# A change to a kernel

A Trainium2 kernel in Tile. Each change is traced through the code before it is run; then its result is given, and at the end why.

## The inputs

From the reference program:

~~~python
D_MODEL = 1024
BATCH = 1
SEQ = 512
DEPTH = 2
CHUNK = 64
N_MEM = 256
D_MIX = D_MODEL
D_A = D_MIX // 2
D_B = D_MIX - D_A
HGRN_KDIM = 128
HGRN_HEADS = D_A // HGRN_KDIM
HGRN_VDIM = D_A // HGRN_HEADS
POOL_WINDOWS = (2, 4, 8, 16)
POOL_GROUPS = len(POOL_WINDOWS)
POOL_CH = D_B // POOL_GROUPS
D_IN = 4 * D_A + D_B
D_FF = ((8 * D_MODEL // 3) + 127) // 128 * 128
XA_HEADS = 4
XA_HEAD_DIM = D_MODEL // XA_HEADS
EPS = 1e-6
kernel_name = 'hymba_hgrn2_pool_macaron_memxattn'
_drawn_inputs = setup_inputs
def setup_inputs(seed: int = 0) -> dict:
    key = jax.random.key(seed)
    ks = jax.random.split(key, 24)
    f32 = jnp.float32
    def nrm(k, shape, scale):
        return jax.random.normal(k, shape, f32) * scale
    def gain(k, shape):
        return 1.0 + 0.1 * jax.random.normal(k, shape, f32)
    L, D, F = DEPTH, D_MODEL, D_FF
    return {
        'x': nrm(ks[0], (BATCH, SEQ, D), 1.0),
        'mem': nrm(ks[1], (BATCH, N_MEM, D), 1.0),
        'ffn1_norm': gain(ks[2], (L, D)),
        'ffn1_w1': nrm(ks[3], (L, D, F), D ** -0.5),
        'ffn1_w3': nrm(ks[4], (L, D, F), D ** -0.5),
        'ffn1_w2': nrm(ks[5], (L, F, D), F ** -0.5),
        'mix_norm': gain(ks[6], (L, D)),
        'w_in': nrm(ks[7], (L, D, D_IN), D ** -0.5),
        'lb_logits': nrm(ks[8], (L, D_A), 1.0),
        'hgrn_norm': gain(ks[9], (L, D_A)),
        'pool_w': nrm(ks[10], (L, POOL_GROUPS, POOL_CH, POOL_CH), POOL_CH ** -0.5),
        'pool_scale': gain(ks[11], (L, D_B)),
        'w_out': nrm(ks[12], (L, D_MIX, D), D_MIX ** -0.5),
        'xa_norm': gain(ks[13], (L, D)),
        'mem_norm': gain(ks[14], (L, D)),
        'xa_wq': nrm(ks[15], (L, D, D), D ** -0.5),
        'xa_wkv': nrm(ks[16], (L, D, 2 * D), D ** -0.5),
        'xa_wo': nrm(ks[17], (L, D, D), D ** -0.5),
        'ffn2_norm': gain(ks[18], (L, D)),
        'ffn2_w1': nrm(ks[19], (L, D, F), D ** -0.5),
        'ffn2_w3': nrm(ks[20], (L, D, F), D ** -0.5),
        'ffn2_w2': nrm(ks[21], (L, F, D), F ** -0.5),
        'final_norm': gain(ks[22], (D,)),
    }
def setup_inputs(seed=0):
    import zlib
    import numpy as np
    out = dict(_drawn_inputs(seed))
    spreads = {}
    factors = {'xa_norm': 4.622, 'mem_norm': 3.164}
    for name, (base, spread) in spreads.items():
        noise = np.random.default_rng([zlib.crc32(name.encode()), seed]).standard_normal(out[name].shape)
        drawn = base * np.exp(spread * noise) if base else spread * noise
        out[name] = __import__('jax').numpy.asarray(drawn.astype(out[name].dtype))
    for name, factor in factors.items():
        out[name] = (out[name] * factor).astype(out[name].dtype)
    return out
~~~

## The kernel

This version passes the check below. Parts that the changes do not touch are left out, as marked.

~~~python
from contextlib import ExitStack
import concourse.bass as bass
import concourse.tile as tile
from concourse import mybir
from concourse._compat import with_exitstack
F32 = mybir.dt.float32
F32R = mybir.dt.float32r
I32 = mybir.dt.int32
AF = mybir.ActivationFunctionType
ALU = mybir.AluOpType
AX = mybir.AxisListType
P = 128
D = 1024
T = 512
M = 256
L = 2
NK = D // P
NT = T // P
DA = 512
H = 4
FF = 2816
NJ = FF // P
EPS = 1e-6
# ... lines 24 to 31 left out
VROW = {}
# ... lines 33 to 37 left out
def trunk_kernel(ctx: ExitStack, tc: tile.TileContext, ap: dict, out: bass.AP):
    nc = tc.nc
    pe, act, dve, pool = nc.tensor, nc.scalar, nc.vector, nc.gpsimd
    const = ctx.enter_context(tc.tile_pool(name="const", bufs=1))
    sp = ctx.enter_context(tc.tile_pool(name="sp", bufs=SLOTS))
    tp = ctx.enter_context(tc.tile_pool(name="tp", bufs=2))
    sm = ctx.enter_context(tc.tile_pool(name="sm", bufs=3))
    pacc = ctx.enter_context(tc.tile_pool(name="pacc", bufs=4, space=bass.MemoryType.PSUM))
    pp = ctx.enter_context(tc.tile_pool(name="pp", bufs=4, space=bass.MemoryType.PSUM))
    def acc_tile():
        return pacc.tile([P, 512], F32, tag="acc", name="acc")
    def ps_tile():
        return pp.tile([P, 512], F32, tag="ps", name="ps")
# ... lines 51 to 55 left out
    def split(hi, lo, src, scale=None):
# ... lines 57 to 62 left out
    def mm3(o, a, b, start, stop, more=False):
        pe.matmul(o, a[0], b[0], start=start, stop=False, skip_group_check=more)
        pe.matmul(o, a[0], b[1], start=False, stop=False, skip_group_check=more)
        pe.matmul(o, a[1], b[0], start=False, stop=stop, skip_group_check=more)
    class Weights:
        SPLIT, LOAD = 5, 7
# ... lines 69 to 80 left out
        def ahead(self, i, n):
# ... lines 82 to 86 left out
        def load(self, i):
            if i in self.raw or i in self.hl:
                return
            if len(self.src[i]) == 2:
                c1, c2 = self.src[i]
                s1, t1 = s_tile([P, NK, P], F32, "wsum"), s_tile([P, NK, P], F32, "raw")
# ... lines 93 to 100 left out
            src, a, b = self.src[i]
            t = s_tile([P, 1024], F32, "raw")
            tv = t[:, :a * b].rearrange("p (a b) -> p a b", b=b)
            nc.sync.dma_start(tv, src)
            self.raw[i] = t
        def cut(self, i):
# ... lines 107 to 110 left out
            if len(self.src[i]) == 2:
# ... lines 112 to 117 left out
                yield
                h1, l1 = pair()
                split(h1, l1, s1)
                yield
                s2 = s_tile([P, 1024], F32, "wsum")
                dve.tensor_tensor(s2[:, :512], s1[:, 512:], a11, op=ALU.add)
                dve.tensor_tensor(s2[:, 512:], s2[:, :512], a12, op=ALU.add)
                yield
                h2, l2 = pair()
                split(h2, l2, s2)
                yield
# ... lines 129 to 133 left out
                yield
                return
            _, a, b = self.src[i]
            hi, lo = s_tile([P, 1024], F32R, "whi"), s_tile([P, 1024], F32R, "wlo")
            n = a * b
            split(hi[:, :n], lo[:, :n], raw[:, :n])
            self.hl[i] = tuple(t[:, :n].rearrange("p (a b) -> p a b", b=b) for t in (hi, lo))
            yield
        def step(self):
            while self.todo:
                if next(self.todo[0], self) is self:
                    self.todo.pop(0)
                else:
                    return
        def half(self, i, c, what):
            src, a, b = self.src[i]
            if i not in self.raw:
                self.raw[i] = s_tile([P, 1024], F32, "raw")
                self.hl[i] = tuple(s_tile([P, NK, P], F32R, x) for x in ("whi", "wlo"))
            t = self.raw[i].rearrange("p (a b) -> p a b", b=b)[:, 4 * c:4 * c + 4]
            if what == "load":
                nc.sync.dma_start(t, src[:, 4 * c:4 * c + 4])
            else:
                hi, lo = self.hl[i]
                split(hi[:, 4 * c:4 * c + 4], lo[:, 4 * c:4 * c + 4], t)
                if c:
                    self.raw.pop(i)
        def next(self):
            i = self.at
            self.at += 1
            while self.todo:
                self.step()
            block = len(self.src[i]) == 2
            near = any(len(x) == 2 for x in self.src[i:i + 4])
            ahead = [*self.ahead(i, 4 if near else self.SPLIT)]
            if i + 3 == len(self.src) - 1:
                ahead.append(i + 3)
            for j in ahead:
                if j not in self.hl:
                    self.todo.append(self.cut(j))
                    if not block or j == i:
                        while self.todo:
                            self.step()
            for j in self.ahead(i, self.LOAD):
                self.load(j)
            return self.hl.pop(i)
    def groups(nk, order=None):
# ... lines 181 to 186 stand in the diff
        for w1, w3, w2 in (("ffn1_w1", "ffn1_w3", "ffn1_w2"), ("ffn2_w1", "ffn2_w3", "ffn2_w2")):
            for lo, hi in PARTS:
                for j in range(lo, hi):
                    if j < PLAIN[2 * l + (w1 == "ffn2_w1")]:
                        wts.cols(ap[w1][l], j)
                        wts.cols(ap[w3][l], j)
                    elif j % 2 == 0:
                        wts.block(ap[w1][l], j)
                        wts.block(ap[w3][l], j)
                if hi == NJ and w1 == "ffn2_w1" and l == L - 1:
                    for k in [*range(lo, hi)] * 2:
                        wts.rows(ap[w2][l], k, 1, 0, D)
                else:
                    wts.project(ap[w2][l][lo * P:hi * P, :], hi - lo)
            if w1 == "ffn1_w1":
                for c in (4, 5, 6, 7, 0, 1, 2, 3, 12, 13, 14, 15):
                    wts.cols(ap["w_in"][l], c)
                for k in range(0, NK, 2):
                    wts.rows(ap["w_in_v"][l], k, 2, 0, DA)
                for g in POOL_ORDER:
                    wts.cols(ap["w_in"][l], 16 + g)
                wts.project(ap["w_out"][l], NK, MIX_OUT)
                for c in range(NK):
                    wts.cols(ap["xa_wk"][l], c)
                for c in range(NK):
                    wts.cols(ap["xa_wq"][l], c)
                for k in range(NK):
                    wts.rows(ap["xa_wv"][l], k, 1, 0, D)
                wts.project(ap["xa_wo"][l], NK)
    xall = const.tile([P, NK, T], F32, name="xall")
    xT = [xall[:, d] for d in range(NK)]
    vec = const.tile([P, NV], F32, name="vec")
    nc.scalar.dma_start(vec, ap["vec"])
    for c, ce, half in ((0, 1, 0), (1, 2, None), (2, 4, 1), (4, 6, None), (6, 8, None)):
        nc.sync.dma_start(xall[:, c:ce], ap["x"][:, c:ce])
        if half is not None:
            wts.half(0, half, "load")
            wts.half(1, half, "load")
    fixed = const.tile([P, P + 16 + 64 * len(MASKS)], F32, name="fixed")
    nc.sync.dma_start(fixed, ap["fixed"])
    ident = fixed[:, :P]
# ... lines 228 to 234 left out
    act.copy(ones_r, ones)
    nhalf = const.tile([P, 4], F32, name="nhalf")
    pool.memset(nhalf, -0.5)
# ... lines 238 to 240 left out
    lbt = const.tile([P, L, H], F32, name="lbt")
    olb = const.tile([P, L, H], F32, name="olb")
    def lower_bounds():
        at = VROW["lb_logits"]
        lg = [vec[:, at + l * H:at + (l + 1) * H] for l in range(L)]
        lmx = sm.tile([P, H], F32, tag="lmx", name="lmx", bufs=1)
        le = sm.tile([P, L, H], F32, tag="le", name="le", bufs=1)
        lsum = sm.tile([P, H], F32, tag="lsum", name="lsum", bufs=1)
# ... lines 249 to 252 left out
        dve.tensor_tensor(lsum, le[:, 0], le[:, 1], op=ALU.add)
# ... lines 254 to 257 left out
        dve.tensor_tensor(lsum, le[:, 0], le[:, 1], op=ALU.add)
        dve.tensor_tensor(lbt[:, 1], lsum, le[:, 0], op=ALU.subtract)
        dve.tensor_scalar(olb, lbt, -1.0, 1.0, op0=ALU.mult, op1=ALU.add)
    memr = const.tile([P, M], F32, name="memr")
    def prepare_mem():
        mr = [s_tile([P, D], F32, "mraw") for _ in range(2)]
        for i in range(2):
            nc.sync.dma_start(mr[i], ap["mem"][i * P:(i + 1) * P, :])
        yield
        mss = sm.tile([P, 2], F32, tag="mss", name="mss", bufs=1)
# ... lines 268 to 276 left out
    def col_rsqrt(sq, inv, tag, tile=acc_tile):
        ps = tile()
# ... lines 279 to 282 left out
        col = sm.tile([P, NT], F32, tag=tag, name=tag)
        pool.tensor_tensor(col, v, nhalf, op=ALU.pow)
        return col
    def diagonals(col, n=NT):
# ... lines 287 to 300 left out
    class Norm:
        def __init__(self, gain, l, row=True, late=2, rest=2, far=4):
# ... lines 303 to 309 left out
        def add(self, d):
            self.part(d)
            self.square(d)
        def part(self, d):
            hi, lo = h_pair()
# ... lines 315 to 320 left out
                s = tp.tile([P, T], F32, tag="sq", name="sq", bufs=4)
# ... lines 322 to 331 left out
        def tick(self):
            self.ticks += 1
            if self.ticks == self.late:
                self.col = col_rsqrt(self.sq, 1.0 / D, "rcol")
                if self.row:
                    self.dg = diagonals(self.col)
            if self.ticks == self.late + self.rest and self.row:
                pr = col_to_row(self.dg)
                self.r = tp.tile([P, T], F32, tag="rrow", name="rrow", bufs=1)
                act.copy(self.r, pr)
                for fn in self.waiting:
                    fn()
# ... lines 344 to 348 left out
    def project(nk, parts, f, after, order=None, tiles=(ps_tile, acc_tile), between=()):
        gs = groups(nk, order)
        between = list(between)
        late = []
        for half in range(2):
            accs = [tiles[half]() for _ in range(4)]
            for gi, g in enumerate(gs):
                whl = wts.next()
                n = len(g)
                last = gi == len(gs) - 1
# ... lines 359 to 377 left out
    def col_matmul(ps, parts, n=T, tick=None):
        whl = wts.next()
        for k in range(NK):
            mm3(ps[:, :n], (whl[0][:, k, :], whl[1][:, k, :]), parts[k], start=k == 0, stop=k == NK - 1)
            if tick and k % 2:
                tick()
    HT = T // 2
    class Pairs:
# ... lines 386 to 390 left out
        def operands(self):
# ... lines 392 to 399 left out
            def cut(f, ts):
                hi, lo = self.b[f]
# ... lines 402 to 406 left out
            def sums(fn, a, b):
                t = s_tile([P, 4, HT], F32, "bsum")
                for i in range(2):
                    fn(t[:, 2 * i:2 * i + 2], a[i], b[i])
                return t
# ... lines 412 to 423 left out
            t1 = sums(less, b11, b12)
# ... lines 425 to 439 left out
            t3 = sums(less, b22, b12)
# ... lines 441 to 446 left out
        def product(self, ps, a, b, start):
            a, b = self.w[a], self.b[b]
            for k in range(4):
                mm3(ps[:, :HT], (a[0][:, k], a[1][:, k]), (b[0][:, k], b[1][:, k]), start=start and k == 0, stop=k == 3,
                    more=not start)
# ... lines 452 to 494 left out
    class Gate:
        def __init__(self):
            self.t = [tp.tile([P, T], F32, tag="gate", name="gate", bufs=4) for _ in range(2)]
        def add(self, i, half, ps, t):
            o = self.t[i][:, half * HT:(half + 1) * HT]
            dve.tensor_tensor(o, ps[:, :HT], t, op=ALU.add)
            if half:
                o = self.t[0] if i == 0 else o
                act.activation(o, o, AF.Silu, scale=-1.0 if i else 1.0)
        def done(self, ps):
            act.activation(self.t[1][:, :HT], ps[:, :HT], AF.Silu, scale=-1.0)
    class Up:
# ... lines 507 to 509 left out
            self.t = [tp.tile([P, T], F32, tag="up", name="up", bufs=3) for _ in range(2)]
        def add(self, i, half, ps, t):
            o = self.t[i][:, half * HT:(half + 1) * HT]
            dve.tensor_tensor(o, ps[:, :HT], t, op=ALU.add)
            if i:
                dve.scalar_tensor_tensor(o, o, -1.0, self.gate.t[1][:, HT:], op0=ALU.mult, op1=ALU.mult)
            elif half:
                dve.tensor_tensor(self.t[0], self.t[0], self.gate.t[0], op=ALU.mult)
                split(self.a[0][0], self.a[0][1], self.t[0])
# ... lines 519 to 521 left out
    def ffn(norm, plain, after, start=None, between=None):
# ... lines 523 to 532 left out
        for lo, hi in PARTS:
            a = []
            for j in range(lo, hi):
                if j >= plain:
                    ahl = s_tile([P, 2, T], F32R, "ahl")
                    a.append((ahl[:, 0], ahl[:, 1]))
                    if j % 2:
                        gate = Gate()
# ... lines 541 to 550 left out
                t1 = tp.tile([P, T], F32, tag="gate", name="t1", bufs=4)
# ... lines 552 to 556 left out
                if p3 is None:
                    p3 = ps_tile()
                    col_matmul(p3, norm.h, tick=norm.tick)
                t3 = tp.tile([P, T], F32, tag="up", name="t3", bufs=3)
                ahl = s_tile([P, 2, T], F32R, "ahl")
                def right(p3=p3, t1=t1, t3=t3, ahl=ahl):
                    dve.tensor_tensor(t3, p3, norm.r, op=ALU.mult)
                    pool.tensor_tensor(t3, t1, t3, op=ALU.mult)
                    split(ahl[:, 0], ahl[:, 1], t3)
# ... lines 566 to 568 left out
            for _ in operands:
                pass
            pairs.close()
            if hi == NJ and after is None:
                return a
            project(hi - lo, a, 0.5, after if hi == NJ else (lambda d: None), tiles=(acc_tile, ps_tile),
                    between=[lambda: next(between, None)] * 8 if between and hi == NJ else ())
    def mix(l, norm, mem, after):
        f = [s_tile([P, 2, T], F32, "f") for _ in range(2)]
        kg = [s_tile([P, 2, T], F32, "kg") for _ in range(2)]
        q = [s_tile([P, 2, T], F32, "q") for _ in range(2)]
        qf = [s_tile([P, 2, T], F32, "qf") for _ in range(2)]
        atd = [s_tile([P, 2, NT, P], F32, "atd") for _ in range(2)]
        pw = s_tile([P, 4, P], F32, "pw")
        nc.sync.dma_start(pw, ap["pool_w"][l])
        for h in range(H):
            ps = ps_tile()
            col_matmul(ps, norm.h, tick=norm.tick)
            def forget(h=h, ps=ps):
                z = tp.tile([P, T], F32, tag="gate", name="z", bufs=4)
                sn = tp.tile([P, T], F32, tag="up", name="sn", bufs=3)
                dve.tensor_tensor(z, ps, norm.r, op=ALU.mult)
                act.activation(sn, z, AF.Sigmoid, scale=-1.0)
                act.activation(z, z, AF.Sigmoid)
                dve.tensor_scalar(f[h // 2][:, h % 2], z, olb[:, l, h:h + 1], lbt[:, l, h:h + 1], op0=ALU.mult, op1=ALU.add)
                dve.tensor_scalar(kg[h // 2][:, h % 2], sn, olb[:, l, h:h + 1], None, op0=ALU.mult)
            norm.then(forget)
        r = norm.r
        for h in range(H):
            ps = ps_tile()
            col_matmul(ps, norm.h)
            dve.tensor_tensor(q[h // 2][:, h % 2], ps, r, op=ALU.mult)
            pool.tensor_tensor(qf[h // 2][:, h % 2], q[h // 2][:, h % 2], f[h // 2][:, h % 2], op=ALU.mult)
        last = []
        def products(a, b):
            t = tp.tile([P, T], F32, tag="sq", name="qk", bufs=4)
            hl = s_tile([P, 2, T], F32R, "qkp")
            pool.tensor_tensor(t if len(a.shape) == 2 else t.rearrange("p (h n) -> p h n", h=2), a, b, op=ALU.mult)
            split(hl[:, 0], hl[:, 1], t)
            return hl
# ... lines 609 to 611 left out
        def place(g, m, rows):
            o = atd[g].rearrange("p h i (b e j) -> p (h i) b e j", e=2, j=m)[:, :, :, 1, :]
            src = rows.rearrange("p (x b j) -> p x b j", x=2 * NT, j=m)
            mk = masks[m].rearrange("p (o b j) -> p o b j", o=1, j=m).broadcast_to([P, 2 * NT, 64 // m, m])
            dve.copy_predicated(o, mk, src)
        keys = [None, None]
        def first_halves(g, m):
            keys[g] = tp.tile([P, T], F32, tag="sq", name="keys", bufs=4)
            src = kg[g].rearrange("p h (b e j) -> p h b e j", e=2, j=m)[:, :, :, 0, :]
            if m > 4:
                act.copy(keys[g].rearrange("p (h b j) -> p h b j", h=2, j=m), src)
                return
            for hh in range(2):
                dst = keys[g][:, hh * HT:(hh + 1) * HT].rearrange("p (i j b) -> p i b j", i=NT, j=m)
                act.copy(dst, src[:, hh].rearrange("p (i b) j -> p i b j", i=NT))
        spreads = [s_tile([P, 2, T], F32, "spread") for _ in range(2)]
        for t in spreads:
            pool.memset(t, 0.0)
        spread = {m: spreads[i % 2] for i, m in enumerate((2, 4, 8, 16))}
        packed = [None]
        def dense(g, m):
            ps = ps_tile()
            for hh in range(2):
                for i in range(NT):
                    c = hh * HT + i * 64
                    b = qf[g][:, hh, i * P:(i + 1) * P].rearrange("p (b e j) -> p b e j", e=2, j=m)[:, :, 1, :]
                    pe.matmul(ps[0:64, c:c + 64], keys[g][:, c:c + 64], b, start=True, stop=True)
            if m == 32:
# ... lines 640 to 646 stand in the diff
            act.copy(packed[0][:, g], ps[0:64])
            if g == 1:
                n = max(m, 64 // m)
                for x in range(64 // n):
                    rows = slice(x, P, 2 * m) if m <= 4 else slice(2 * m * x, 2 * m * x + m)
                    nc.scalar.dma_start(spread[m][rows], packed[0][x * n:(x + 1) * n])
        def levels():
            tot = f
            odd = [qf[g].rearrange("p h (n e) -> p h n e", e=2)[:, :, :, 1] for g in range(2)]
            even = [kg[g].rearrange("p h (n e) -> p h n e", e=2)[:, :, :, 0] for g in range(2)]
            near = [[products(q[g][:, hh], kg[g][:, hh]) for hh in range(2)] + [products(odd[g], even[g])] for g in range(2)]
            yield
# ... lines 659 to 664 stand in the diff
                            ps = ps_tile()
                            column_sums(ps, near[g][hh])
                            dve.tensor_tensor(atd[g][:, hh], ps.rearrange("p (i t) -> p i t", t=P),
                                              ident.rearrange("p (o t) -> p o t", o=1).broadcast_to([P, NT, P]), op=ALU.mult)
                            yield
# ... lines 670 to 686 stand in the diff
                    tx = tot[g].rearrange("p h (b e) -> p (h b) e", e=2)
                    dve.tensor_tensor(kv[:, :, 0, :], kv[:, :, 0, :], tx[:, :, 1:2].broadcast_to([P, 2 * nb, m]), op=ALU.mult)
                    dve.tensor_tensor(qv[:, :, 1, :], qv[:, :, 1, :], tx[:, :, 0:1].broadcast_to([P, 2 * nb, m]), op=ALU.mult)
                    nt_ = s_tile([P, 2, nb], F32, "tot") if m == 1 else sm.tile([P, 2, nb], F32, tag=f"tot{m}", name="tot", bufs=2)
                    dve.tensor_tensor(nt_, tv[:, :, :, 0], tv[:, :, :, 1], op=ALU.mult)
# ... lines 692 to 748 stand in the diff
            wh, wl = wts.next()
            for e in range(2):
                k = 2 * k2 + e
                for i in range(NT):
# ... lines 753 to 759 stand in the diff
        pts = {}
# ... lines 761 to 767 stand in the diff
            dve.tensor_tensor(u[:, 16:], ps, r, op=ALU.mult)
            src, dst, w_ = u, sa, 1
            while w_ < win:
                pool.tensor_tensor(dst[:, 16:], src[:, 16:], src[:, 16 - w_:16 + T - w_], op=ALU.add)
                src, dst = dst, (sb if dst is sa else sa)
                w_ *= 2
            pt = tp.tile([P, T], F32, tag="gate" if g % 2 else "up", name="pt", bufs=4 if g % 2 else 3)
            dve.scalar_tensor_tensor(pt, src[:, 16:], 1.0 / win, u[:, 16:], op0=ALU.mult, op1=ALU.subtract)
# ... lines 776 to 782 stand in the diff
            hi, lo = h_pair()
            split(hi, lo, ps, scale=vcol("pool_scale", l, g))
            parts[4 + g] = (hi, lo)
        o = [None] * H
        def read(h):
            g, hh = h // 2, h % 2
            ps = ps_tile()
            for i in range(NT):
                sl = slice(i * P, (i + 1) * P)
                pe.matmul(ps[:, sl], atd[g][:, hh, i], v[i // 2][:, i % 2, h * P:(h + 1) * P], start=True, stop=i == 0)
                if i:
                    pe.matmul(ps[:, sl], qf[g][:, hh, sl], st[g][:, hh, i - 1], start=False, stop=True)
            sq = tp.tile([P, T], F32, tag="sq", name="osq", bufs=4)
            act.activation(sq, ps, AF.Square)
            ss = sm.tile([P, NT], F32, tag="oss", name="oss")
            dve.reduce_sum(ss, sq.rearrange("p (i d) -> p i d", d=P), axis=AX.X)
            dve.tensor_scalar(ss, ss, 1.0 / P, EPS, op0=ALU.mult, op1=ALU.add)
            col = sm.tile([P, NT], F32, tag="ocol", name="ocol")
            pool.tensor_tensor(col, ss, nhalf, op=ALU.pow)
            o[h] = tp.tile([P, T], F32, tag="gate" if h % 2 else "up", name="o", bufs=4 if h % 2 else 3)
            dve.tensor_tensor(o[h].rearrange("p (i d) -> p i d", d=P), ps.rearrange("p (i d) -> p i d", d=P),
                              col.rearrange("p (i o) -> p i o", o=1).broadcast_to([P, NT, P]), op=ALU.mult)
        def emit(h):
            ps = ps_tile()
            for i in range(NT):
                pe.transpose(ps[:, i * P:(i + 1) * P], o[h][:, i * P:(i + 1) * P], ident)
            t = tp.tile([P, T], F32, tag="sq", name="og", bufs=4)
            dve.scalar_tensor_tensor(t, ps, vcol("hgrn_norm", l, h), sg[h // 2][:, h % 2], op0=ALU.mult, op1=ALU.mult)
# ... lines 811 to 817 stand in the diff
        for k2 in range(NK // 2):
            mt = s_tile([P, 2, M], F32, "mt")
            nc.sync.dma_start(mt, ap["memT"][:, 2 * k2:2 * k2 + 2])
            yield
            dve.tensor_tensor(mt, mt, memr.rearrange("p (o m) -> p o m", o=1).broadcast_to([P, 2, M]), op=ALU.mult)
            t = s_tile([P, 2, 2, M], F32R, "mn")
            for e in range(2):
                k = 2 * k2 + e
                split(t[:, 0, e], t[:, 1, e], mt[:, e], scale=vcol("mem_norm", l, k))
                mn.append((t[:, 0, e], t[:, 1, e]))
            yield
    def xattn(l, norm, mn, after):
        kT = []
        for c in range(NK):
            ps = ps_tile()
            col_matmul(ps, mn, n=M)
            if c % 2 == 0:
                t = s_tile([P, 2, 2, M], F32R, "kT")
            split(t[:, 0, c % 2], t[:, 1, c % 2], ps[:, :M])
            kT.append((t[:, 0, c % 2], t[:, 1, c % 2]))
            if c % 3 == 2:
                norm.tick()
        qT = []
        for c in range(NK):
            ps = ps_tile()
            col_matmul(ps, norm.h)
            t = s_tile([P, 2, T], F32R, "qT")
            split(t[:, 0], t[:, 1], ps)
            qT.append((t[:, 0], t[:, 1]))
        sr = sm.tile([P, NT], F32, tag="sr", name="sr", bufs=2)
        dve.tensor_scalar(sr, norm.col, XSCALE, None, op0=ALU.mult)
        pr = []
        for i in range(NT):
            sl = slice(i * P, (i + 1) * P)
            pi = s_tile([P, XH, M], F32, "p")
            mx = sm.tile([P, XH], F32, tag="mx", name="mx")
            su = sm.tile([P, XH], F32, tag="su", name="su")
            for hp_ in range(2):
                ps = ps_tile()
                for hh in range(2):
                    h = 2 * hp_ + hh
                    for c in range(2):
                        x = qT[2 * h + c]
                        mm3(ps[:, hh * M:(hh + 1) * M], (x[0][:, sl], x[1][:, sl]), kT[2 * h + c], start=c == 0, stop=c == 1)
# ... lines 862 to 864 left out
                for hh in range(2):
                    h = 2 * hp_ + hh
                    act.activation(pi[:, h], ps[:, hh * M:(hh + 1) * M], AF.Exp, bias=mx[:, h:h + 1], scale=sr[:, i:i + 1],
                                   accum_out=su[:, h:h + 1])
# ... lines 869 to 872 left out
        v = [(s_tile([P, D], F32R, "vh"), s_tile([P, D], F32R, "vl")) for _ in range(2)]
        accs = [acc_tile() for _ in range(4)]
        for k in range(NK):
            wh, wl = wts.next()
            last = k == NK - 1
            for hf in range(2):
                cs = slice(hf * 512, (hf + 1) * 512)
                for i in range(2):
                    sl = slice(i * P, (i + 1) * P)
                    mm3(accs[2 * hf + i], (mn[k][0][:, sl], mn[k][1][:, sl]), (wh[:, 0, cs], wl[:, 0, cs]),
                        start=k == 0, stop=last)
                    if last:
                        split(v[i][0][:, cs], v[i][1][:, cs], accs[2 * hf + i])
        parts = []
        pT = {}
        def turn(h):
            pT[h] = []
            for mc in range(2):
                ps = ps_tile()
                for i in range(NT):
                    pe.transpose(ps[:, i * P:(i + 1) * P], pr[i][:, h, mc * P:(mc + 1) * P], ident)
                t = s_tile([P, 2, T], F32R, "pT")
                split(t[:, 0], t[:, 1], ps)
                pT[h].append((t[:, 0], t[:, 1]))
        def read(h):
            for dc in range(2):
                ps = acc_tile()
                cs = slice(h * 256 + dc * P, h * 256 + (dc + 1) * P)
                for mc in range(2):
                    mm3(ps, (v[mc][0][:, cs], v[mc][1][:, cs]), pT[h][mc], start=mc == 0, stop=mc == 1)
                hi, lo = h_pair()
                split(hi, lo, ps)
                parts.append((hi, lo))
        turn(0), turn(1), read(0), turn(2), read(1), turn(3), read(2), read(3)
        project(NK, parts, 1.0, after)
    def finish(a):
        n = len(a)
# ... lines 910 to 971 stand in the diff
        if d < 4:
            wts.half(d % 2, d // 2, "split")
# ... lines 974 to 990 stand in the diff
        mem = prepare_mem()
        next(mem)
        yield
        yield
        lower_bounds()
        yield
        yield from mem
    for l in range(L):
        nxt = Norm("mix_norm", l)
        if l == 0:
            ffn(norm, PLAIN[0], nxt.add, start=begin, between=early())
        else:
            ffn(norm, PLAIN[2], nxt.add)
        norm, nxt = nxt, Norm("xa_norm", l, row=False)
        mn = []
        mem = memory(l, mn)
        mix(l, norm, mem, nxt.add)
        for _ in mem:
            pass
        norm, nxt = nxt, Norm("ffn2_norm", l)
        xattn(l, norm, mn, nxt.add)
        norm = nxt
        if l + 1 < L:
            nxt = Norm("ffn1_norm", l + 1)
            ffn(norm, PLAIN[1], nxt.add)
            norm = nxt
        else:
            finish(ffn(norm, PLAIN[3], None))
def _layout(inputs):
    import numpy as np
    a = {n: np.asarray(v) for n, v in inputs.items()}
    def cols(w):
        return w.reshape(L, NK, P, -1, P).transpose(0, 3, 2, 1, 4)
    def parts(x):
        return x.T.reshape(NK, P, -1).transpose(1, 0, 2)
# ... lines 1026 to 1030 left out
    o["final_norm"] = a["final_norm"].reshape(1, D)
# ... lines 1032 to 1034 left out
    o["xa_wk"] = cols(a["xa_wkv"][:, :, :D])
    o["xa_wv"] = a["xa_wkv"][:, :, D:]
# ... lines 1037 to 1040 left out
def kernel(**inputs):
    import concourse.bacc as _bacc
    import concourse.tile as _tile
    from concourse.bass_utils import run_bass_kernel_spmd as _run
# ... lines 1045 to 1049 left out
    out = nc.dram_tensor("out_0_dram", (1, T, D), F32, kind="ExternalOutput").ap()
# ... lines 1051 to 1054 left out
~~~

## The check

Each version is built for the chip and then run in the instruction-level simulator with its race detector on. The run must end, and the outputs must be finite and agree with the reference within bounds. A version can fail by a data race, a semaphore race, a deadlock, NaN or inf, wrong values, a read of memory that it has not written, or a refusal by the build. The simulator fills memory that was never written with NaN and refuses most reads of bytes that still belong to an earlier tile. Tile gives a tile its slot at its first write; tiles of one tag take their slots in the order in which the code first writes them, while other ready work may be reordered; a deadlock over slots is found when the kernel is built.

## Change 1, to the kernel above

~~~diff
--- before.py
+++ after.py
@@ -181,6 +181,7 @@
         order = list(order or range(nk))
         return [order[i:i + 2] for i in range(0, nk, 2)]
     wts = Weights()
+    STEPS = (3, 4, 7, 8, 11, 12, 15, 22, 28, 34, 40, 45)
     MIX_OUT = [6, 7, 4, 5, 0, 1, 2, 3]
     POOL_ORDER = [3, 2, 1, 0]
     for l in range(L):
@@ -640,7 +641,7 @@
                 for b in range(2):
                     src = ps[b * 32:b * 32 + 32].rearrange("p (h i t) -> p h i t", h=2, i=NT)[:, :, :, b * 32:b * 32 + 32]
                     for hh in range(2):
-                        dve.tensor_copy(atd[g][b * 64:b * 64 + 32, hh, :, b * 64 + 32:b * 64 + 64], src[:, hh])
+                        act.copy(atd[g][b * 64:b * 64 + 32, hh, :, b * 64 + 32:b * 64 + 64], src[:, hh])
                 return
             if g == 0:
                 packed[0] = s_tile([64, 2, T], F32, "packed")
@@ -659,6 +660,19 @@
             for m in (1, 2, 4, 8, 16, 32, 64):
                 nb = T // (2 * m)
                 tots = [None, None]
+                if 1 < m <= 32:
+                    for g in range(2):
+                        dense(g, m)
+                elif m > 32:
+                    for g in range(2):
+                        ps = ps_tile()
+                        for hh in range(2):
+                            for i in range(NT):
+                                a = kg[g][:, hh, i * P:i * P + 64]
+                                b = qf[g][:, hh, i * P + 64:(i + 1) * P]
+                                pe.matmul(ps[0:64, (hh * NT + i) * 64:(hh * NT + i + 1) * 64], a, b, start=True, stop=True)
+                        act.copy(atd[g][0:64, :, :, 64:128].rearrange("p h i t -> p (h i) t"),
+                                 ps[0:64, :].rearrange("p (x t) -> p x t", t=64))
                 for g in range(2):
                     if m == 1:
                         for hh in range(2):
@@ -670,17 +684,6 @@
                         ps = ps_tile()
                         column_sums(ps, near[g][2])
                         place(g, m, ps)
-                    elif m <= 32:
-                        dense(g, m)
-                    else:
-                        ps = ps_tile()
-                        for hh in range(2):
-                            for i in range(NT):
-                                a = kg[g][:, hh, i * P:i * P + 64]
-                                b = qf[g][:, hh, i * P + 64:(i + 1) * P]
-                                pe.matmul(ps[0:64, (hh * NT + i) * 64:(hh * NT + i + 1) * 64], a, b, start=True, stop=True)
-                        dve.tensor_copy(atd[g][0:64, :, :, 64:128].rearrange("p h i t -> p (h i) t"),
-                                        ps[0:64, :].rearrange("p (x t) -> p x t", t=64))
                     tv = tot[g].rearrange("p h (b e) -> p h b e", e=2)
                     kv = kg[g].rearrange("p h (b e j) -> p (h b) e j", e=2, j=m)
                     qv = qf[g].rearrange("p h (b e j) -> p (h b) e j", e=2, j=m)
@@ -692,57 +695,49 @@
                     tots[g] = nt_
                     if m < 32:
                         first_halves(g, 2 * m)
-                    if g == 1 and 2 < m <= 32:
-                        for x in range(2):
-                            place(x, m // 2, spread[m // 2][:, x])
+                    if m == 1:
+                        yield
+                if 2 < m <= 32:
+                    for g in range(2):
+                        place(g, m // 2, spread[m // 2][:, g])
+                if m > 1:
                     yield
                 tot = tots
             last.extend(tot)
         st = [s_tile([P, 2, NT - 1, P], F32, "st") for _ in range(2)]
-        def states():
-            kt = {}
-            def turn(h):
-                ps = ps_tile()
-                for i in range(NT - 1):
-                    pe.transpose(ps[:, i * P:(i + 1) * P], kg[h // 2][:, h % 2, i * P:(i + 1) * P], ident)
-                kt[h] = tp.tile([P, T], F32, tag="sq", name="kt", bufs=4)
-                act.copy(kt[h][:, :(NT - 1) * P], ps[:, :(NT - 1) * P])
-            def carry(h):
-                g, hh = h // 2, h % 2
-                ps = ps_tile()
-                for i in range(NT - 1):
-                    sl = slice(i * P, (i + 1) * P)
-                    pe.matmul(ps[:, sl], kt[h][:, sl], v[i // 2][:, i % 2, h * P:(h + 1) * P], start=True, stop=True)
-                s = st[g][:, hh]
-                act.copy(s[:, 0], ps[:, :P])
-                for i in range(1, NT - 1):
-                    dve.scalar_tensor_tensor(s[:, i], s[:, i - 1], last[g][:, hh, i:i + 1], ps[:, i * P:(i + 1) * P],
-                                             op0=ALU.mult, op1=ALU.add)
-            for h in range(H):
-                turn(h)
-                yield
-                if h:
-                    carry(h - 1)
-                    yield
-            carry(H - 1)
-        def recurrent():
-            yield from levels()
-            yield from states()
-        lev = recurrent()
-        def step(n=1):
-            for _ in range(n):
-                next(lev, None)
-        step()
+        kt = {}
+        def turn(h):
+            ps = ps_tile()
+            for i in range(NT - 1):
+                pe.transpose(ps[:, i * P:(i + 1) * P], kg[h // 2][:, h % 2, i * P:(i + 1) * P], ident)
+            kt[h] = tp.tile([P, T], F32, tag="sq", name="kt", bufs=4)
+            act.copy(kt[h][:, :(NT - 1) * P], ps[:, :(NT - 1) * P])
+        def carry(h):
+            g, hh = h // 2, h % 2
+            ps = ps_tile()
+            for i in range(NT - 1):
+                sl = slice(i * P, (i + 1) * P)
+                pe.matmul(ps[:, sl], kt[h][:, sl], v[i // 2][:, i % 2, h * P:(h + 1) * P], start=True, stop=True)
+            s = st[g][:, hh]
+            act.copy(s[:, 0], ps[:, :P])
+            for i in range(1, NT - 1):
+                dve.scalar_tensor_tensor(s[:, i], s[:, i - 1], last[g][:, hh, i:i + 1], ps[:, i * P:(i + 1) * P],
+                                         op0=ALU.mult, op1=ALU.add)
+        lev = levels()
+        at = 0
+        def tick():
+            nonlocal at
+            at += 1
+            if at in STEPS:
+                next(lev)
+        next(lev)
         sg = [s_tile([P, 2, T], F32, "sg") for _ in range(2)]
         for h in range(H):
             ps = ps_tile()
-            col_matmul(ps, norm.h)
-            t1 = tp.tile([P, T], F32, tag="gate", name="gz", bufs=4)
-            t3 = tp.tile([P, T], F32, tag="up", name="gs", bufs=3)
+            col_matmul(ps, norm.h, tick=tick)
+            t1 = sg[h // 2][:, h % 2]
             dve.tensor_tensor(t1, ps, r, op=ALU.mult)
-            act.activation(t3, t1, AF.Sigmoid)
-            pool.tensor_tensor(sg[h // 2][:, h % 2], t1, t3, op=ALU.mult)
-            step(2)
+            act.activation(t1, t1, AF.Silu)
         v = [s_tile([P, 2, DA], F32, "v") for _ in range(2)]
         accs = [acc_tile() for _ in range(NT)]
         for k2 in range(NK // 2):
@@ -753,7 +748,7 @@
                     sl = slice(i * P, (i + 1) * P)
                     mm3(accs[i], (norm.h[k][0][:, sl], norm.h[k][1][:, sl]), (wh[:, e], wl[:, e]),
                         start=k == 0, stop=k == NK - 1)
-            step(1)
+                tick(), tick()
         for i in range(NT):
             dve.tensor_scalar(v[i // 2][:, i % 2], accs[i], norm.col[:, i:i + 1], None, op0=ALU.mult)
         parts = [None] * NK
@@ -761,7 +756,7 @@
         for g in POOL_ORDER:
             win = 2 ** (g + 1)
             ps = ps_tile()
-            col_matmul(ps, norm.h)
+            col_matmul(ps, norm.h, tick=tick)
             u, sa, sb = (s_tile([P, 16 + T], F32, x) for x in ("u", "sa", "sb"))
             for t in (u, sa, sb):
                 pool.memset(t[:, :16], 0.0)
@@ -776,7 +771,7 @@
             dve.tensor_tensor(pt[:, :win], src[:, 16:16 + win], cnt[:, :win], op=ALU.mult)
             dve.tensor_tensor(pt[:, :win], pt[:, :win], u[:, 16:16 + win], op=ALU.subtract)
             pts[g] = pt
-            step(2)
+        assert next(lev, None) is None
         def pooled(g):
             ps = ps_tile()
             pe.matmul(ps, pw[:, g], pts[g], start=True, stop=True)
@@ -811,7 +806,8 @@
             hi, lo = h_pair()
             split(hi, lo, t)
             parts[h] = (hi, lo)
-        step(2), pooled(3), step(), pooled(2), step(), pooled(1), step(), read(0), pooled(0), step(2), read(1), read(2), emit(0), read(3), emit(1)
+        pooled(3), turn(0), pooled(2), carry(0), turn(1), pooled(1), carry(1), turn(2), turn(3), pooled(0)
+        carry(2), read(0), carry(3), read(1), read(2), emit(0), read(3), emit(1)
         project(NK, parts, 1.0, after, order=MIX_OUT, tiles=(acc_tile, acc_tile),
                 between=[lambda: emit(2), lambda: emit(3), *[lambda: next(mem, None)] * 8])
     def memory(l, mn):
@@ -910,62 +906,80 @@
         gain = s_tile([P, D], F32, "gain")
         nc.scalar.dma_start(gain, ap["final_norm"].broadcast_to([P, D]))
         y = [s_tile([P, D], F32, "y") for _ in range(NT)]
-        ss = sm.tile([P, NT, 2], F32, tag="fss", name="fss", bufs=1)
-        def turn(i):
+        ss = sm.tile([P, NT, 3], F32, tag="fss", name="fss", bufs=1)
+        def turn(i, tile):
             for hf in range(2):
-                ps = ps_tile()
+                ps = tile()
                 for c in range(4):
                     pe.transpose(ps[:, c * P:(c + 1) * P], xT[hf * 4 + c][:, i * P:(i + 1) * P], ident)
                 act.copy(y[i][:, hf * 512:(hf + 1) * 512], ps)
+        def add(i, at, ps, lo, hi):
+            yi = y[i][:, lo:hi]
+            dve.scalar_tensor_tensor(yi, ps, 0.5, yi, op0=ALU.mult, op1=ALU.add)
+            sq = tp.tile([P, 512], F32, tag="sq", name="fsq", bufs=4)
+            act.activation(sq[:, :hi - lo], yi, AF.Square, accum_out=ss[:, i, at:at + 1])
+        def sums(i):
+            v = sm.tile([P, 1], F32, tag="fv", name="fv", bufs=4)
+            dve.tensor_tensor(v, ss[:, i, 0:1], ss[:, i, 1:2], op=ALU.add)
+            dve.tensor_scalar(v, v, 1.0 / D, EPS, op0=ALU.mult, op1=ALU.add)
+            return v
+        def scale(i, v, ahead=False):
+            y0, y1, sl = y[i][:, :512], y[i][:, 512:], slice(i * P, (i + 1) * P)
+            col = sm.tile([P, 1], F32, tag="fcol", name="fcol", bufs=4)
+            pool.tensor_tensor(col, v, nhalf[:, 0:1], op=ALU.pow)
+            if ahead:
+                act.activation(y0, y0, AF.Copy, scale=col)
+            else:
+                dve.scalar_tensor_tensor(y0, y0, col, gain[:, :512], op0=ALU.mult, op1=ALU.mult)
+            nc.scalar.dma_start(out[0, sl, :512], y0)
+            dve.scalar_tensor_tensor(y1, y1, col, gain[:, 512:], op0=ALU.mult, op1=ALU.mult)
+            nc.sync.dma_start(out[0, sl, 512:], y1)
         tiles = (acc_tile, ps_tile)
+        w = {}
+        def products(ps, i, js, lo, hi, more=False):
+            sl = slice(i * P, (i + 1) * P)
+            for j in js:
+                mm3(ps, (a[j][0][:, sl], a[j][1][:, sl]), (w[j][0][:, 0, lo:hi], w[j][1][:, 0, lo:hi]), start=j == 0, stop=j == n - 1,
+                    more=more)
         for half in range(2):
             mine = (2 * half, 2 * half + 1)
             accs = {(i, hf): tiles[half]() for i in mine for hf in range(2)}
-            w = {}
-            tail = [[n - 4, n - 3, n - 2, n - 1]] if half else [[j] for j in range(n - 4, n)]
-            for js in [[j] for j in range(n - 4)] + tail:
-                for j in js:
-                    w[j] = wts.next()
-                if not half and js[0] < NT:
-                    turn(js[0])
+            for j in range(n - 4 if half else n):
+                w[j] = wts.next()
+                if not half and j < 2:
+                    turn(j, ps_tile)
                 for i in mine:
-                    sl = slice(i * P, (i + 1) * P)
-                    final = half and i == mine[1]
                     for hf in range(2):
-                        cs = slice(hf * 512, (hf + 1) * 512)
-                        for j in js:
-                            mm3(accs[i, hf], (a[j][0][:, sl], a[j][1][:, sl]), (w[j][0][:, 0, cs], w[j][1][:, 0, cs]),
-                                start=j == 0, stop=j == n - 1)
-                        if js[-1] < n - 1:
-                            continue
-                        yi = y[i][:, cs]
-                        dve.scalar_tensor_tensor(yi, accs[i, hf], 0.5, yi, op0=ALU.mult, op1=ALU.add)
-                        sq = tp.tile([P, 512], F32, tag="sq", name="fsq", bufs=4)
-                        act.activation(sq, yi, AF.Square, accum_out=ss[:, i, hf:hf + 1])
-                        if not final:
-                            pool.tensor_tensor(yi, yi, gain[:, cs], op=ALU.mult)
-                    if js[-1] < n - 1:
-                        continue
-                    y0, y1 = y[i][:, :512], y[i][:, 512:]
-                    if final:
-                        dve.tensor_tensor(y0, y0, gain[:, :512], op=ALU.mult)
-                    v = sm.tile([P, 1], F32, tag="fv", name="fv")
-                    dve.tensor_tensor(v, ss[:, i, 0:1], ss[:, i, 1:2], op=ALU.add)
-                    dve.tensor_scalar(v, v, 1.0 / D, EPS, op0=ALU.mult, op1=ALU.add)
-                    col = sm.tile([P, 1], F32, tag="fcol", name="fcol")
-                    pool.tensor_tensor(col, v, nhalf[:, 0:1], op=ALU.pow)
-                    act.activation(y0, y0, AF.Copy, scale=col)
-                    nc.scalar.dma_start(out[0, sl, :512], y0)
-                    if final:
-                        dve.scalar_tensor_tensor(y1, y1, col, gain[:, 512:], op0=ALU.mult, op1=ALU.mult)
-                    else:
-                        dve.tensor_scalar(y1, y1, col, None, op0=ALU.mult)
-                    nc.sync.dma_start(out[0, sl, 512:], y1)
+                        products(accs[i, hf], i, [j], hf * 512, (hf + 1) * 512)
+                        if j == n - 1:
+                            add(i, hf, accs[i, hf], hf * 512, (hf + 1) * 512)
+                if half and j < 2:
+                    turn(2 + j, acc_tile)
+        i, k = 2, 3
+        js = range(n - 4, n)
+        for j in js:
+            w[j] = wts.next()
+        for hf in range(2):
+            products(accs[i, hf], i, js, hf * 512, (hf + 1) * 512)
+            add(i, hf, accs[i, hf], hf * 512, (hf + 1) * 512)
+            scale(hf, sums(hf))
+        products(accs[k, 0], k, js, 0, 512)
+        add(k, 0, accs[k, 0], 0, 512)
+        dve.tensor_tensor(y[k][:, :512], y[k][:, :512], gain[:, :512], op=ALU.mult)
+        scale(i, sums(i))
+        for q in range(2):
+            lo = 512 + 256 * q
+            products(accs[k, 1][:, 256 * q:256 * q + 256], k, js, lo, lo + 256, more=q > 0)
+            add(k, 1 + q, accs[k, 1][:, 256 * q:256 * q + 256], lo, lo + 256)
+            if q == 0:
+                v = sums(k)
+        dve.tensor_scalar(v, ss[:, k, 2:3], 1.0 / D, v, op0=ALU.mult, op1=ALU.add)
+        scale(k, v, ahead=True)
     idle = ps_tile()
     def rest(n):
         for _ in range(n):
             pe.matmul(idle[:, :P], ones, ones, start=True, stop=True)
-    rest(13)
+    rest(11)
     norm = Norm("ffn1_norm", 0, late=1, rest=0, far=0)
     for d in range(NK):
         norm.part(d)
@@ -974,17 +988,13 @@
     def begin(norm):
         ps = [ps_tile(), ps_tile(), acc_tile(), acc_tile()]
         w = {}
-        for p, k2 in ((0, 0), (1, 0), (0, 1), (1, 1), (0, 2), (1, 2), (0, 3), (1, 3),
-                      (2, 0), (2, 1), (2, 2), (2, 3), (3, 0), (3, 1), (3, 2), (3, 3)):
+        for p, k in [(p, k) for k in range(NK) for p in range(2)] + [(p, k) for p in (2, 3) for k in range(NK)]:
             if p not in w:
                 w[p] = wts.next()
-            for k in (2 * k2, 2 * k2 + 1):
-                mm3(ps[p], (w[p][0][:, k], w[p][1][:, k]), norm.h[k], start=k == 0, stop=k == NK - 1)
-            if p < 2 and k2 < 3:
-                rest(2)
-            while norm.n < NK and p + k2 > 3:
+            mm3(ps[p], (w[p][0][:, k], w[p][1][:, k]), norm.h[k], start=k == 0, stop=k == NK - 1)
+            while norm.n < NK and p + k > 7:
                 norm.square(norm.n)
-            if p == 2 and k2 == 2:
+            if p == 2 and k == 5:
                 norm.tick()
         return ps
     def early():
~~~

### Trace

**1. Hunks in order.**
- `STEPS`: twelve tick numbers.
- `dense`, m = 32: the four `atd` copies per g move from `dve` to `act`.
- `levels`: `dense(g, m)` and the m = 64 block move ahead of the per-g update. `place(g, m // 2, ...)` moves out of the per-g loop and still runs after the updates. Yields change.
- `states`/`recurrent`/`step` become plain `turn` and `carry`, with a `tick` counter called inside `col_matmul`.
- `sg` is computed in place with Silu. Tags "gate" and "up" lose a user.
- v loop and pool loop: ticks replace steps. The tail order of mix is written out.
- `finish`: `ss` grows to three columns, `add`/`sums`/`scale` are split out, turns 2 and 3 use acc banks, and the last half-row is cut into two 256-column pieces.
- `rest(13)` becomes `rest(11)`, and `begin` gets a new order without `rest(2)`.

**2. Does the number of `next(lev)` calls match the yields?**
The yields are: one after `near`; at m = 1, per g, two in the `hh` loop and one from `if m == 1: yield`, giving 6; then one for each of m = 2, 4, 8, 16, 32, 64, giving 6. The total is 13.

The calls are one direct `next(lev)` plus the ticks in STEPS. `col_matmul` ticks on odd k, so 4 times per call. The sg loop gives 16. The v loop runs `tick(), tick()` inside `for e`, so 4·2·2 = 16, reaching 32. The pool loop gives 16, reaching 48. The last step, 45, is reached, so all twelve fire: 13 calls, with no StopIteration.

The assertion alone proves little, because a bare yield also returns None. By count, however, the fourteenth call starts after the m = 64 yield, runs `tot = tots` and `last.extend(tot)`, and ends. `last` is therefore filled before any `carry`.

**3. Does the moved `dense` read the right keys and `qf`?**
At m = 1 the updates run first, then `first_halves(g, 2)` for each g. At m = 2, `dense(0, 2)` and `dense(1, 2)` read keys and `qf` as updated at level 1, before level 2 multiplies `qv`. Formerly `dense(1, m)` came after g = 0's update, which touches only index 0, so values agree. At m = 16, `first_halves(g, 32)` feeds `dense(g, 32)` at the next level. At m = 32, `if m < 32` is false and no keys are made. At m = 64 the products read `kg` and `qf` before that level's multiply.

Tag "sq" has four slots: two old keys, then two new ones whose predecessors have already been read by `dense`. Nothing in the sg, v or pool loops shown writes a "sq" tile.

**4. Are the spread buffers overwritten before `place` reads them?**
`spread` maps 2 to s0, 4 to s1, 8 to s0 and 16 to s1. At level 4, `dense(·, 4)` sends to s1 and `place(g, 2)` reads s0. At level 8, `dense` fills s0, after level 4's place in program order, and `place(g, 4)` reads s1. At level 32, `dense` returns early and `place(g, 16)` reads s1. The write-after-read on s0 is ordered by the tracked accesses of one tile.

`packed[0]` is created at g = 0 and sent at g = 1, with both calls now adjacent.

**5. Does `place(g, 16)` after `dense(g, 32)` damage `atd`?**
`dense(32)` writes rows b·64 to b·64+31 and columns b·64+32 to b·64+63. For m = 16 a correct mask admits only columns in the row's own 32-block, such as rows 0–15 with columns 16–31. The sets are disjoint if the masks mean this; their construction is left out, but they served the old order, where place(·, 16) also ran at level 32, after `dense(0, 32)` and `dense(1, 32)`. The relative order is thus what it was.

**6. Is the `act.copy` legal?**
It reads fp32 PSUM from partition 0 or 32 and writes SBUF from 0 or 64. The Trainium skill's PSUM page gives ScalarE read access to PSUM. Both starts are quadrant starts and the span is 32. Of shifts between quadrants on ScalarE the Trainium skill does not say; nothing printed forbids one.

**7. Ticks inside an open accumulation.**
With `col_matmul`'s `ps` open, a level step takes further ps tiles. Two from `dense` plus one is three of four slots. Their readers (`act.copy`, or on `dve` `place` and, at m = 1, the `tensor_tensor` with `ident`) do not depend on the open tile. Each tile is its own bank, so a `start` in one does not clear the other's bits. No slot cycle appears here.

**8. Tail of mix.**
`carry(h)` follows `turn(h)` for h = 0 to 3. `read(h)` follows `carry(h)`: `carry(2), read(0), carry(3), read(1), read(2)`, `read(3)` later. `st` slices 0..2 are written before `st[g][:, hh, i - 1]` is read. At most kt2 and kt3 are live together in "sq", beside osq.

"up" receives pt2, pt0, o0, o2 on three slots; `pooled(2)` and `pooled(0)` precede `read(2)`. The new `sg` view is written by `dve` before Silu reads it, and Silu equals the removed product with the sigmoid.

SLOTS and `s_tile` are left out. `kg` and the levels advance at nearly the old pace (m = 2 finished by the end of sg, m = 8 by the end of v), so peak use looks close to the old.

**9. `finish`, banks and weights.**
Half 0: four acc banks, turns 0 and 1 in ps. Half 1: four ps banks, turns 2 and 3 in acc banks, freed by half 0's four adds. `y[2]` and `y[3]` are written at j = 0 and 1, before their adds.

Weights: half 0 takes n, half 1 takes n−4 and then 4, which matches `[*range(lo, hi)] * 2`. Four `y` tiles now coexist in half 1, where half 0 formerly held four. Near the end of the weight list prefetch dwindles, so the four held pairs add no new peak.

**10. The split last half-row.**
`accs[3, 1]` accumulates 512 columns for j below n−4, with start at j = 0. The tail pieces have start false, so no bits are cleared, and has_written stays set per column. Piece 0 ends with stop; the PSUM page says stop has no effect on hardware. Would the group checker object to piece 1 after that stop? `more=q > 0` passes `skip_group_check`. Piece 0 keeps the check on, continuing an open group on a subset of it; the checker's exact rule is not printed, which leaves a small risk.

Does PE write piece 1 while `dve` reads piece 0 in that bank? Same-tensor bank tracking orders the pair.

**11. Statistics.**
`sums(3)` runs after columns 0 and 1 are accumulated, giving (s0+s1)/D + EPS. Then `v = ss[:, k, 2:3]/D + v`, in place on [P, 1]: correct. Column 2 is read only for k = 3. Gain is applied to `y0` once for k (`ahead` uses Copy with `col`), and once through `scalar_tensor_tensor` elsewhere. Squares precede gain.

**12. `begin`.**
Weights are fetched in the order 0, 1, 2, 3. The squares all fire at (1, 7), as 8 > 7, before the tick at (2, 5), the same point as before. `idle` is released after `rest(11)`.

**13. Weighing.**
No fault is certain. The riskiest new access is piece 1 of `accs[3, 1]`, covered by `more=q > 0` and by start being false. What remains is unseen slot capacity and group checking. The forecast is a pass.

Verdict before the run: it passes the check (chance of passing: 80 in 100).

### Result

The version passed the check.

## Why change 1 passed

A near version deadlocked:

~~~text
DeadlockException: Deadlock detected!
Tile ps_19180 (needed by I-19181, InstMatmult from kernel.py::914) is waiting for a slot of tag 'ps' (without tag= or offset=, a tile's tag is its name) of pool 'pp' (bufs=4); all of that tag's slots are held by ps_19160, ps_19161, ps_19162, ps_19163.
If the tiles on a line above must be live at the same time, raise bufs= for their tag or give some of them another tag.
  line 1060, in kernel: with _tile.TileContext(nc, schedule_with_timeline_sim=True) as tc:
~~~

From that version to this one:

~~~diff
--- before.py
+++ after.py
@@ -908,7 +908,7 @@
         y = [s_tile([P, D], F32, "y") for _ in range(NT)]
         ss = sm.tile([P, NT, 3], F32, tag="fss", name="fss", bufs=1)
-        def turn(i):
+        def turn(i, tile):
             for hf in range(2):
-                ps = ps_tile()
+                ps = tile()
                 for c in range(4):
                     pe.transpose(ps[:, c * P:(c + 1) * P], xT[hf * 4 + c][:, i * P:(i + 1) * P], ident)
@@ -937,8 +937,9 @@
         tiles = (acc_tile, ps_tile)
         w = {}
-        def products(ps, i, js, lo, hi):
+        def products(ps, i, js, lo, hi, more=False):
             sl = slice(i * P, (i + 1) * P)
             for j in js:
-                mm3(ps, (a[j][0][:, sl], a[j][1][:, sl]), (w[j][0][:, 0, lo:hi], w[j][1][:, 0, lo:hi]), start=j == 0, stop=j == n - 1)
+                mm3(ps, (a[j][0][:, sl], a[j][1][:, sl]), (w[j][0][:, 0, lo:hi], w[j][1][:, 0, lo:hi]), start=j == 0, stop=j == n - 1,
+                    more=more)
         for half in range(2):
             mine = (2 * half, 2 * half + 1)
@@ -947,5 +948,5 @@
                 w[j] = wts.next()
                 if not half and j < 2:
-                    turn(j)
+                    turn(j, ps_tile)
                 for i in mine:
                     for hf in range(2):
@@ -954,5 +955,5 @@
                             add(i, hf, accs[i, hf], hf * 512, (hf + 1) * 512)
                 if half and j < 2:
-                    turn(2 + j)
+                    turn(2 + j, acc_tile)
         i, k = 2, 3
         js = range(n - 4, n)
@@ -969,5 +970,5 @@
         for q in range(2):
             lo = 512 + 256 * q
-            products(accs[k, 1][:, 256 * q:256 * q + 256], k, js, lo, lo + 256)
+            products(accs[k, 1][:, 256 * q:256 * q + 256], k, js, lo, lo + 256, more=q > 0)
             add(k, 1 + q, accs[k, 1][:, 256 * q:256 * q + 256], lo, lo + 256)
             if q == 0:
~~~

The near version broke over PSUM slots in `finish`. In half 1, `tiles = (acc_tile, ps_tile)` gives the four accumulators all four `ps` slots (`bufs=4`), and they stay open until the tail. Change 1 also moves turns 2 and 3 into that half. `turn(2 + j, acc_tile)` keeps it right: half 0's four `acc` tiles are each read by `add` at `j == n - 1`, so those slots come free without any half 1 result.

The near version took `ps_tile()` inside `turn`. Counting from its hunk header, the blamed 914 is the `pe.transpose` there. `ps_19180` waits while `ps_19160` to `ps_19163` hold the tag. The message does not say what these tiles are for, but their four consecutive numbers fit the four half 1 accumulators, which one comprehension makes and which are all written before `turn(2)`. The `more` lines of the diff take no slot and have no part in this deadlock. They free only at their `add`, and the `add` for row 2 reads the `y[2]` that the waiting turn must write, so the wait closes on itself.

Before the change, all four turns stood in half 0 (`if not half and js[0] < NT`), while the accumulators were in `acc`.

The deciding rule, from the message and the check's text, is that a tile waits for a slot of its tag until a holder is released. The near version gave no program, so nothing reached a chip.

The trace in hindsight. Step 9 decided it: "turns 2 and 3 in acc banks, freed by half 0's four adds". The recounts hold: 13 yields against 1 + 12 calls; 48 ticks; squares first at p + k = 8; m = 2 done after the gate loop and m = 8 after the value loop.

Step 1 leaves out that the m = 64 copy also moved from `dve` to `act`; step 6 tests only the m = 32 copies.

Left-out lines carry the `s_tile` capacity in step 8, "prefetch dwindles" in step 9 and the masks in step 5. The pass settles, for the build and simulator, the group-check doubt in step 10 and the slot-capacity doubt. The quadrant shift on ScalarE in step 6 is not run on a chip.

To carry over. When a change moves a PSUM-using helper into a loop whose accumulators hold every slot of a tag, check which tag the helper draws from and whether that tag's holders are released without the helper's own result.
